# Forward pass of a two-layer encoder with feed-forward, mixer and attention stages

A Trainium2 kernel in Tile, and a series of changes to it. Each change is traced through the code, then its result is given.

The kernel keeps 256 rows of 1024 activations in two SBUF tiles `h` and passes them through feed-forward, mixer, feed-forward and `second` stages. `Stream` loads the weights in order on the sync queue and splits each piece into a high and a low F32R part, and `mm3` adds three TensorE products per chunk in PSUM. While `block` runs a projection it calls `slot()`, which first runs deferred closures that have become due and then steps generators for convolution and attention from `work` and `filler`. The Python issue order fixes which write each read sees, and the framework derives all semaphores and tile slots from it. A final RMS normalisation of `h` is sent to `out`.

## The inputs

The reference program's inputs, by name, type and shape:

~~~text
x: float32 [1, 256, 1024]
ffn1_pre_g: float32 [2, 1024]
ffn1_post_g: float32 [2, 1024]
ffn1_w_gate: float32 [2, 1024, 2816]
ffn1_w_up: float32 [2, 1024, 2816]
ffn1_w_down: float32 [2, 2816, 1024]
mix_pre_g: float32 [2, 1024]
mix_post_g: float32 [2, 1024]
w_in: float32 [2, 1024, 9736]
a_conv_w: float32 [2, 3, 512]
a_w_out: float32 [2, 512, 1024]
b_conv_w: float32 [2, 31, 512]
b_conv_b: float32 [2, 512]
b_ln_g: float32 [2, 512]
b_ln_b: float32 [2, 512]
b_w_out: float32 [2, 512, 1024]
c_lam_q1: float32 [2, 64]
c_lam_k1: float32 [2, 64]
c_lam_q2: float32 [2, 64]
c_lam_k2: float32 [2, 64]
c_subln_g: float32 [2, 128]
c_w_out: float32 [2, 512, 1024]
d_forget_b: float32 [2, 8]
d_w_out: float32 [2, 512, 1024]
w_o: float32 [2, 1024, 1024]
ffn2_pre_g: float32 [2, 1024]
ffn2_post_g: float32 [2, 1024]
ffn2_w_gate: float32 [2, 1024, 2816]
ffn2_w_up: float32 [2, 1024, 2816]
ffn2_w_down: float32 [2, 2816, 1024]
norm_g_2: float32 [2, 1024]
w_in_2: float32 [2, 1024, 2656]
a_q_norm_2: float32 [2, 64]
a_k_norm_2: float32 [2, 64]
b_sink_2: float32 [2, 6]
c_q_norm_2: float32 [2, 192]
c_kv_norm_2: float32 [2, 128]
c_w_uq_2: float32 [2, 192, 384]
c_w_ukv_2: float32 [2, 128, 512]
w_out_2: float32 [2, 1024, 1024]
final_g_2: float32 [1024]
~~~

## The kernel

This version passes the check below. Parts that the changes do not touch are left out, as marked.

~~~python
import math
import concourse.bass as bass
import concourse.tile as tile
from concourse import mybir
from concourse._compat import with_exitstack
F32 = mybir.dt.float32
F32R = mybir.dt.float32r
BF16 = mybir.dt.bfloat16
AF = mybir.ActivationFunctionType
ALU = mybir.AluOpType
AX = mybir.AxisListType
PSUM = bass.MemoryType.PSUM
P = 128
DM = 1024
SEQ = 256
NTB = SEQ // P
KD = DM // P
DFF = 2816
DEPTH = 2
EPS = 1e-6
NEG = -1.0e30
BIG = 3.0e38
SUB_COLS = 1024
N_RAW = 4
N_SUB = 8
RATE = 0.8
WINDOW = 4
BRANCHES = ["a", "d", "b", "c"]
GATE_OFF = {"a": 5640, "b": 5640 + DM, "c": 5640 + 2 * DM, "d": 5640 + 3 * DM}
FF_PANELS = [(i * 512, 512) for i in range(DFF // 512)]
FF_LAST = (DFF // 512 * 512, DFF % 512)
MIX_PANELS = {
    "ac": (512, 512), "ax": (1024, 512), "ab": (0, 512), "bg": (2048, 512), "ba": (1536, 512),
    "dv": (5120, 512), "dq": (4096, 512), "dk": (4608, 512), "cq": (2560, 512), "ck": (3072, 512), "cv": (3584, 512),
}
TWO_PANELS = {
    "c1": (2048, 352), "aqk": (0, 512), "avg": (512, 512), "cg": (2400, 256), "bqk": (1024, 512), "bvg": (1536, 512),
}
OUT_ORDER = [6, 7, 0, 1, 2, 3, 4, 5]
class Stream:
    def __init__(self, nc, raw_p, sub_p):
        self.nc, self.raw_p, self.sub_p = nc, raw_p, sub_p
        self.subs = []
        self.first = {}
        self.chunks = {}
        self.raw = {}
        self.pair = {}
        self.next_raw = 0
        self.next_sub = 0
        self.used = 0
        self.free = 0
    def plan(self, key, parts, chunks, order=None):
        n = sum(c for _, c in parts)
        order = order or list(range(chunks))
        ks = 1 if order != sorted(order) else max(1, min(chunks, SUB_COLS // n))
        self.first[key] = (len(self.subs), ks)
        self.chunks[key] = chunks
        for i in range(0, chunks, ks):
            self.subs.append((parts, order[i], min(ks, chunks - i), n))
    def _load(self, j):
        parts, k0, ks, n = self.subs[j]
        t = self.raw_p.tile([P, SUB_COLS], F32, tag="raw", name="raw")
        v = t[:, : ks * n].rearrange("p (k n) -> p k n", n=n)
        c = 0
        for src, m in parts:
            rows = src[k0 * P : (k0 + ks) * P, :]
            self.nc.sync.dma_start(out=v[:, :, c : c + m], in_=rows.rearrange("(k p) n -> p k n", p=P))
            c += m
        self.raw[j] = t
    def load(self, upto):
        while self.next_raw <= min(upto, len(self.subs) - 1):
            self._load(self.next_raw)
            self.next_raw += 1
    def _split(self):
        j = self.next_sub
        self.next_sub += 1
        self.load(j + N_RAW - 1)
        _, _, ks, n = self.subs[j]
        src = self.raw.pop(j)[:, : ks * n]
        hi = self.sub_p.tile([P, SUB_COLS], F32R, tag="whi", name="whi")
        lo = self.sub_p.tile([P, SUB_COLS], F32R, tag="wlo", name="wlo")
        self.nc.scalar.copy(hi[:, : ks * n], src)
        self.nc.vector.tensor_tensor(out=lo[:, : ks * n], in0=src, in1=hi[:, : ks * n].bitcast(F32), op=ALU.subtract)
        self.pair[j] = (hi, lo)
    def ahead(self):
        while self.next_sub < min(self.free + N_SUB, len(self.subs)):
            self._split()
        self.free = self.used
    def get(self, key, k):
        f, ks = self.first[key]
        j = f + k // ks
        while self.next_sub <= j:
            self._split()
        n = self.subs[j][3]
        hi, lo = self.pair[j]
        o = (k % ks) * n
        return hi[:, o : o + n], lo[:, o : o + n]
    def done(self, key, k):
        f, ks = self.first[key]
        j = f + k // ks
        if (k + 1) % ks == 0 or k + 1 == self.chunks[key]:
            assert j == self.used
            self.pair.pop(j)
            self.used = j + 1
@with_exitstack
def encoder_kernel(ctx, tc, I, C, out, upto=None):
    nc = tc.nc
    V, S, G, T = nc.vector, nc.scalar, nc.gpsimd, nc.tensor
    def pool(name, bufs, space=None):
        if space is None:
            return ctx.enter_context(tc.tile_pool(name=name, bufs=bufs))
        return ctx.enter_context(tc.tile_pool(name=name, bufs=bufs, space=space))
    W = Stream(nc, pool("raw", N_RAW), pool("sub", N_SUB))
# ... lines 114 to 128 left out
    def t2(nm, w=512, dt=F32):
        return t2_p.tile([P, w], dt, tag="t2", name=nm)
    def small(nm, w=1):
        return s_p.tile([P, w], F32, tag=nm, name=nm)
    def tb(t):
        return slice(t * P, (t + 1) * P)
    def acc_ps(nm):
        return ps_acc.tile([P, 512], F32, tag="acc", name=nm)
    def mm_ps():
        return ps_mm.tile([P, 512], F32, tag="mm", name="mm")
    nhalf = c_p.tile([P, 8], F32, name="nhalf")
    V.memset(nhalf, -0.5)
    ident = c_p.tile([P, P], F32, name="ident")
    h = [h_p.tile([P, DM], F32, name=f"h{t}") for t in range(NTB)]
    def cols(w, c0, n):
        return (w[:, c0 : c0 + n], n)
    def plan_ffn(l, w):
        g, u, d = I[f"ffn{w}_w_gate"][l], I[f"ffn{w}_w_up"][l], I[f"ffn{w}_w_down"][l]
        for i, (c0, n) in enumerate(FF_PANELS):
            W.plan((l, w, "g", i), [cols(g, c0, n)], KD)
            W.plan((l, w, "u", i), [cols(u, c0, n)], KD)
        W.plan((l, w, "gu"), [cols(g, *FF_LAST), cols(u, *FF_LAST)], KD)
        W.plan((l, w, "d"), [cols(d, 0, DM)], DFF // P)
    for l in range(DEPTH):
        plan_ffn(l, 1)
        for nm, (c0, n) in MIX_PANELS.items():
            W.plan((l, "m", nm), [cols(I["w_in"][l], c0, n)], KD)
        for b in BRANCHES:
            for i in range(2):
                W.plan((l, "m", "g" + b, i), [cols(I["w_in"][l], GATE_OFF[b] + 512 * i, 512)], KD)
                W.plan((l, "m", "o" + b, i), [cols(I[b + "_w_out"][l], 512 * i, 512)], 4)
        W.plan((l, "m", "wo"), [cols(I["w_o"][l], 0, DM)], KD)
        plan_ffn(l, 2)
    for l in range(DEPTH):
        for nm, (c0, n) in TWO_PANELS.items():
            W.plan((l, "s", nm), [cols(I["w_in_2"][l], c0, n)], KD)
        W.plan((l, "s", "wo"), [cols(I["w_out_2"][l], 0, DM)], KD, order=OUT_ORDER)
    clock = [0]
    later = []
    work = []
    filler = []
    purse = [0.0]
    ready = set()
    def defer(fn, d=3):
        later.append((clock[0] + d, fn))
    def step(q, w):
        try:
            cost, d = next(w[2])
            w[0] = clock[0] + d
            return cost
        except StopIteration:
            q.remove(w)
            return 0.0
    def start(name, gens):
        work.extend([0, name, g] for g in gens)
    def slot():
# ... lines 185 to 187 left out
        later[:] = [x for x in later if x[0] > clock[0]]
        for _, fn in due:
            fn()
        purse[0] = min(purse[0] + RATE, 2 * RATE)
        for w in list(work[:WINDOW]):
            if purse[0] > 0 and w[0] <= clock[0]:
                purse[0] -= step(work, w)
        while filler and purse[0] > 0:
            purse[0] -= step(filler, filler[0])
    def finish(name):
        for q in (filler, work):
            while True:
                mine = [w for w in q if w[1] == name][:WINDOW]
                if not mine:
                    break
                for w in mine:
                    step(q, w)
    def flush():
        while later:
            later.pop(0)[1]()
    def bcast(src, n, pl, tag):
        t = pl.tile([P, n], F32, tag=tag, name=tag)
        nc.sync.dma_start(out=t, in_=src.partition_broadcast(P))
        return t
    def rpow(ms, w=1, tag="rstd", n=1.0, more=None):
        m = small(tag + "m", w)
        if more is not None:
            V.tensor_scalar(out=m, in0=ms, scalar1=more, scalar2=EPS, op0=ALU.add, op1=ALU.add)
        else:
            V.tensor_scalar(out=m, in0=ms, scalar1=1.0 / n, scalar2=EPS, op0=ALU.mult, op1=ALU.add)
        r = small(tag, w)
        G.tensor_tensor(out=r, in0=m, in1=nhalf[:, :w], op=ALU.pow)
        return r
    def sumsq(src, w, scale=1.0, acc=None):
        j = t2("junk", DM, BF16)
        if acc is None:
            acc = small("ss")
        S.activation(j[:, :w], src, AF.Square, scale=scale, accum_out=acc)
        return acc
    def tr_ps():
        return ps_tr.tile([P, 512], F32, tag="tr", name="tr")
    def tr(p, src, n=4, w=P):
        for i in range(n):
            T.transpose(p[:w, i * P : (i + 1) * P], src[:, i * w : (i + 1) * w], ident)
    def c3(p, n):
        return p[:, : n * P].rearrange("p (c t) -> p c t", t=P)
    def heads(x, nh):
        return x.rearrange("p (h d) -> p h d", h=nh)
    def split_ps(p, hi, lo, scale=None):
        if scale is None:
            S.copy(hi, p)
            V.tensor_tensor(out=lo, in0=p, in1=hi.bitcast(F32), op=ALU.subtract)
        else:
            S.activation(hi, p, AF.Copy if isinstance(scale, float) else AF.Identity, scale=scale)
            V.scalar_tensor_tensor(out=lo, in0=p, scalar=scale, in1=hi.bitcast(F32), op0=ALU.mult, op1=ALU.subtract)
    def pair8(nm):
        return [b8_p.tile([P, KD, SEQ], F32R, tag="b8", name=nm + x) for x in "hl"] + [set()]
    def pair4(nm):
        t = b8_p.tile([P, 2, 4, SEQ], F32R, tag="b8", name=nm)
        return [t[:, 0], t[:, 1], set()]
    def to_T(src, X, t, c0=0, n=4, scale=None):
        p = tr_ps()
        tr(p, src, n)
        split_ps(c3(p, n), X[0][:, c0 : c0 + n, tb(t)], X[1][:, c0 : c0 + n, tb(t)], scale)
        X[2].update((c, t) for c in range(c0, c0 + n))
    def to_T32(src, dst, t):
        p = tr_ps()
        tr(p, src, 4)
        S.copy(dst[:, :, tb(t)], c3(p, 4))
    def start_norm(gvec):
        gB = bcast(gvec, DM, g_p, "g")
        X = pair8("u")
        rs = {}
        def go(t, d):
            x = x4_p.tile([P, DM], F32, tag="x4", name="xg")
            for i in range(2):
                sl = slice(i * 512, (i + 1) * 512)
                V.tensor_tensor(out=x[:, sl], in0=h[t][:, sl], in1=gB[:, sl], op=ALU.mult)
                fn = lambda sl=sl, i=i: to_T(x[:, sl], X, t, c0=4 * i)
                if d:
                    defer(fn, d + i)
                else:
                    fn()
            rs[t] = rpow(sumsq(h[t], DM, scale=1.0 / 32), tag=f"rs{t}")
        return X, rs, go
    def first_norm(gvec):
        g8 = c_p.tile([KD, P], F32, name="g8")
        nc.sync.dma_start(out=g8, in_=gvec.rearrange("(k p) -> k p", p=P))
        nc.sync.dma_start(out=ident, in_=C["ident"])
        gT = c_p.tile([P, KD], F32, name="gT")
        X = pair8("u")
        rs = {}
        def prep():
            p = tr_ps()
            T.transpose(p[:, 0:KD], g8, ident[:KD, :KD])
            V.tensor_copy(gT, p[:, 0:KD])
        def go(t):
            for c0 in (0, 4):
                p = tr_ps()
                tr(p, h[t][:, c0 * P : (c0 + 4) * P])
                for c in range(4):
                    k = c0 + c
                    split_ps(p[:, tb(c)], X[0][:, k, tb(t)], X[1][:, k, tb(t)], gT[:, k : k + 1])
                    X[2].add((k, t))
            rs[t] = rpow(sumsq(h[t], DM, scale=1.0 / 32), tag=f"rs{t}")
        return X, rs, prep, go
    def start_final():
        gB = bcast(I["final_g_2"], DM, g_p, "g")
        def go(t, d):
            x = x4_p.tile([P, DM], F32, tag="x4", name="xf")
            ms = []
            for i in range(2):
                sl = slice(i * 512, (i + 1) * 512)
                V.tensor_tensor(out=x[:, sl], in0=h[t][:, sl], in1=gB[:, sl], op=ALU.mult)
                ms.append(sumsq(h[t][:, sl], 512, scale=1.0 / 32, acc=small(f"ss{i}")))
            r = rpow(ms[0], tag="fin", more=ms[1])
            for i in range(2):
                sl = slice(i * 512, (i + 1) * 512)
                if i == 0:
                    S.activation(x[:, sl], x[:, sl], AF.Identity, scale=r)
                else:
                    V.tensor_scalar(out=x[:, sl], in0=x[:, sl], scalar1=r, scalar2=None, op0=ALU.mult)
                (nc.sync if i == 0 else nc.scalar).dma_start(out=out[0, tb(t), sl], in_=x[:, sl])
        return None, None, go
    def mm3(outs, X, xk, t, key, k, first, last, extra=None):
        wh, wl = W.get(key, k)
        assert (xk, t) in X[2]
        c = 0
        cuts = []
        for o in outs:
            cuts.append((o, wh[:, c : c + o.shape[-1]], wl[:, c : c + o.shape[-1]]))
            c += o.shape[-1]
        if extra:
            cuts.append((extra[0], extra[1][:, xk], extra[2][:, xk]))
        for o, a, b in cuts:
            T.matmul(o, lhsT=X[0][:, xk, tb(t)], rhs=a, start=first, stop=False)
            T.matmul(o, lhsT=X[0][:, xk, tb(t)], rhs=b, start=False, stop=False)
        for o, a, _ in cuts:
            T.matmul(o, lhsT=X[1][:, xk, tb(t)], rhs=a, start=False, stop=last)
        if t == NTB - 1:
            W.done(key, k)
    def block(key, X, n, t, evac, nk=KD, extra=None):
        p = mm_ps()
        if extra:
            p2 = tr_ps()[:, : extra[0].shape[-1]]
        for k in range(nk):
            mm3([p[:, :n]], X, k, t, key, k, k == 0, k == nk - 1, (p2, *extra) if extra else None)
            if k % 2 == 1 and k < nk - 1:
                slot()
        evac(t, (p, p2) if extra else p)
        slot()
    def panels(jobs, X, nk=KD):
        for t in range(NTB):
            for key, n, evac in jobs:
                block(key, X, n, t, evac, nk)
    def panel(key, X, n, evac, nk=KD, extra=None):
        for t in range(NTB):
            block(key, X, n, t, evac, nk, extra)
# ... lines 346 to 360 left out
    def post(acc, t, gB, scale):
        ms = [sumsq(acc[i], 512, scale=1.0 / 32, acc=small(f"ss{i}")) for i in range(2)]
        r = rpow(ms[0], tag="post", more=ms[1])
        x = x4_p.tile([P, DM], F32, tag="x4", name="xp")
        for i in range(2):
            sl = slice(i * 512, (i + 1) * 512)
            V.scalar_tensor_tensor(out=x[:, sl], in0=acc[i], scalar=r, in1=gB[:, sl], op0=ALU.mult, op1=ALU.mult)
            V.scalar_tensor_tensor(out=h[t][:, sl], in0=x[:, sl], scalar=scale, in1=h[t][:, sl], op0=ALU.mult, op1=ALU.add)
    def sandwich(key, XK, nk, tail, pg, scale, nxt):
        state = nxt()
        for t, acc in wide(key, XK, nk, tail):
            post(acc, t, pg, scale)
            if state:
                state[2](t, 5)
        return state
    def ffn(l, w, U, rs, nxt):
        pg = bcast(I[f"ffn{w}_post_g"][l], DM, g_p, "g")
        H = [pair8("ht") for _ in range(3)]
        jobs = []
        for i, (c0, n) in enumerate(FF_PANELS):
            sg = {}
            def ev_g(t, p, sg=sg):
                sg[t] = t2("sg")
                S.activation(sg[t], p, AF.Silu, scale=rs[t])
            def ev_u(t, p, sg=sg, i=i):
                x = t2("hx")
                V.scalar_tensor_tensor(out=x, in0=p, scalar=rs[t], in1=sg[t], op0=ALU.mult, op1=ALU.mult)
                defer(lambda: to_T(x, H[i // 2], t, c0=4 * (i % 2)))
            jobs += [((l, w, "g", i), n, ev_g), ((l, w, "u", i), n, ev_u)]
        def ev_gu(t, p):
            x = t2("sgu")
            S.activation(x[:, :256], p[:, :256], AF.Silu, scale=rs[t])
            V.scalar_tensor_tensor(out=x[:, 256:], in0=p[:, 256:], scalar=rs[t], in1=x[:, :256], op0=ALU.mult, op1=ALU.mult)
            defer(lambda: to_T(x[:, 256:], H[2], t, c0=4, n=2), 4)
        n0 = 0 if (l, w) == (0, 1) else 2
        panels(jobs[:n0], U)
        for k, n, ev in jobs[n0:]:
            panel(k, U, n, ev)
        panel((l, w, "gu"), U, 512, ev_gu)
        return sandwich((l, w, "d"), lambda k: (H[k // KD], k % KD), DFF // P, 6, pg, 0.5, nxt)
    def mixer(l, U, rs, tab, nxt):
        lam_init = 0.8 - 0.6 * math.exp(-0.3 * l)
        def key(*a):
            return (l, "m") + a
        def scaled(dst, p, t):
            S.activation(dst, p, AF.Identity, scale=rs[t])
        pg = bcast(I["mix_post_g"][l], DM, g_p, "g")
        fb = bcast(I["d_forget_b"][l], 8, l_p, "fb")
        sub_g = l_p.tile([P, 1], F32, tag="subg", name="subg")
        nlam = l_p.tile([P, 1], F32, tag="nlam", name="nlam")
        cw = l_p.tile([P, 4, 37], F32, tag="cw", name="cw")
# ... lines 412 to 414 left out
        for src, n in ((I["b_conv_w"][l], 31), (I["b_conv_b"][l : l + 1], 1), (I["b_ln_g"][l : l + 1], 1), (I["b_ln_b"][l : l + 1], 1), (I["a_conv_w"][l], 3)):
            nc.sync.dma_start(out=rows[r0 : r0 + n, :], in_=src)
            r0 += n
        nc.sync.dma_start(out=sub_g, in_=I["c_subln_g"][l].rearrange("(p o) -> p o", o=1))
        lv = t2("lamv", 256).rearrange("p (i d) -> p i d", i=4)
        for i, nm in enumerate(("q1", "k1", "q2", "k2")):
            nc.sync.dma_start(out=lv[:, i, :], in_=I["c_lam_" + nm][l].partition_broadcast(P))
        def vectors():
            p = tr_ps()
            for c in range(4):
                T.transpose(p[:, c * P : c * P + 37], rows[:37, c * P : (c + 1) * P], ident[:37, :37])
            V.tensor_copy(cw, c3(p, 4)[:, :, 0:37])
            for t in range(NTB):
                hrs[t] = small(f"hrs{t}")
                V.tensor_scalar(out=hrs[t], in0=rs[t], scalar1=0.5, scalar2=None, op0=ALU.mult)
            V.tensor_scalar(out=sub_g, in0=sub_g, scalar1=1.0 - lam_init, scalar2=None, op0=ALU.mult)
            lj = t2("lamj", 64)
            ls2 = small("lams", 2)
            for i in range(2):
                V.tensor_tensor_reduce(lj, lv[:, 2 * i, :], lv[:, 2 * i + 1, :], 1.0, 0.0, ALU.mult, ALU.add, ls2[:, i : i + 1])
            return ls2
        st = {}
        yp = y_p.tile([P, 4, SEQ + 2], F32, tag="y", name="yp")
        G.memset(yp[:, :, 0:2], 0.0)
        def ev_ac(t, p):
            st["ac", t] = t2("ac")
            scaled(st["ac", t], p, t)
        def to_y(x, y, o, t):
            q = tr_ps()
            tr(q, x)
            S.copy(y[:, :, o + t * P : o + (t + 1) * P], c3(q, 4))
        def ev_ax(t, p):
            x = t2("pa")
            V.scalar_tensor_tensor(out=x, in0=p, scalar=rs[t], in1=st.pop(("ac", t)), op0=ALU.mult, op1=ALU.mult)
            defer(lambda: to_y(x, yp, 2, t))
        ca = x4_p.tile([P, 4, SEQ], F32, tag="x4", name="ca")
        def conv_a():
            for c in range(4):
                V.tensor_scalar(out=ca[:, c], in0=yp[:, c, 0:SEQ], scalar1=cw[:, c, 34:35], scalar2=None, op0=ALU.mult)
                for j in (1, 2):
                    V.scalar_tensor_tensor(out=ca[:, c], in0=yp[:, c, j : j + SEQ], scalar=cw[:, c, 34 + j : 35 + j], in1=ca[:, c], op0=ALU.mult, op1=ALU.add)
                yield 0.8, 0
        OT = {}
        def ev_ab(t, p):
            x = t2("ab")
            scaled(x, p, t)
            def fn():
                if t == 0:
                    finish("conv_a")
                    OT["a"] = pair4("at")
                q = tr_ps()
                tr(q, x)
                f = c3(t2("af"), 4)
                V.tensor_tensor(out=f, in0=c3(q, 4), in1=ca[:, :, tb(t)], op=ALU.mult)
                hi, lo = OT["a"][0][:, :, tb(t)], OT["a"][1][:, :, tb(t)]
                S.copy(hi, f)
                V.tensor_tensor(out=lo, in0=f, in1=hi.bitcast(F32), op=ALU.subtract)
                OT["a"][2].update((c, t) for c in range(4))
            defer(fn)
        panels([(key("ac"), 512, ev_ac), (key("ax"), 512, ev_ax)], U)
        ls2 = vectors()
        slot()
        start("conv_a", [conv_a()])
        panel(key("ab"), U, 512, ev_ab)
        slot()
        yb = y_p.tile([P, 4, SEQ + 30], F32, tag="y", name="yb")
        G.memset(yb[:, :, 0:30], 0.0)
        def ev_bg(t, p):
            st["bg", t] = t2("bg")
            S.activation(st["bg", t], p, AF.Sigmoid, scale=rs[t])
        def ev_ba(t, p):
            x = t2("ba")
            V.scalar_tensor_tensor(out=x, in0=p, scalar=rs[t], in1=st.pop(("bg", t)), op0=ALU.mult, op1=ALU.mult)
            defer(lambda: to_y(x, yb, 30, t))
        panel(key("bg"), U, 512, ev_bg)
        panel(key("ba"), U, 512, ev_ba)
        def conv_b():
            cb = x4_p.tile([P, 4, SEQ], F32, tag="x4", name="cb")
            for c in range(4):
                V.tensor_scalar(out=cb[:, c], in0=yb[:, c, 0:SEQ], scalar1=cw[:, c, 0:1], scalar2=cw[:, c, 31:32], op0=ALU.mult, op1=ALU.add)
                for j in range(1, 31):
                    V.scalar_tensor_tensor(out=cb[:, c], in0=yb[:, c, j : j + SEQ], scalar=cw[:, c, j : j + 1], in1=cb[:, c], op0=ALU.mult, op1=ALU.add)
                    yield 0.33, 0
            start("b", [norm_b(cb, t) for t in range(NTB)])
        def norm_b(cb, t):
            p = tr_ps()
            for c in range(4):
                T.transpose(p[:, c * P : (c + 1) * P], cb[:, c, tb(t)], ident)
            bs = small("bst", 6)
            V.bn_stats(out=bs, in_=p)
            mv = small("bmv", 2)
            V.bn_aggr(out=mv, in_=bs)
            r = rpow(mv[:, 1:2], tag="ln")
            x = t2("lnx")
            V.tensor_scalar(out=x, in0=p, scalar1=mv[:, 0:1], scalar2=r, op0=ALU.subtract, op1=ALU.mult)
            yield 1.4, 4
            q = tr_ps()
            tr(q, x)
            v = t2("lnv")
            for c in range(4):
# ... lines 515 to 524 left out
        dcv = b8_p.tile([P, 2, NTB, 512], F32, tag="b8", name="dcv")
        dqk = b8_p.tile([P, 2, 4, SEQ], F32, tag="b8", name="dqk")
        T8 = b8_p.tile([P, 8, SEQ], F32, tag="b8", name="T8")
        diag = tab["mask"].unsqueeze(1).to_broadcast([P, 8, P])
        z8 = {}
        wf32 = l_p.tile([P, KD, 8], F32, tag="wf32", name="wf32")
        nc.sync.dma_start(out=wf32, in_=I["w_in"][l][:, 5632:5640].rearrange("(k p) n -> p k n", p=P))
        wf = l_p.tile([P, 2, KD, 8], F32R, tag="wf", name="wf")
# ... lines 533 to 554 left out
        def cums():
            pc = tr_ps()
            T.matmul(pc[:8, 0:SEQ], lhsT=z8[0][0], rhs=tab["tri"], start=True, stop=False)
            T.matmul(pc[:8, P:SEQ], lhsT=z8[1][0], rhs=tab["tri"][:, 0:P], start=False, stop=True)
            c8 = t2("c8")
            S.activation(c8[:8, 0:SEQ], pc[:8, 0:SEQ], AF.Copy, scale=-8.0)
            scr = dram_p.tile([8, SEQ], F32, tag="scr", name="scr")
            nc.gpsimd.dma_start(out=scr, in_=c8[:8, 0:SEQ])
            nc.gpsimd.dma_start(out=T8, in_=scr.rearrange("h t -> (h t)").partition_broadcast(P).rearrange("p (h t) -> p h t", h=8))
            G.tensor_tensor(out=T8[:, :, P:SEQ], in0=T8[:, :, P:SEQ], in1=diag, op=ALU.add)
            defer(lambda: have.update(("T8", t) for t in range(NTB)), 6)
        have = set()
        def ev_T(dst, nm):
            def ev(t, p):
                x = t2("qk")
                scaled(x, p, t)
                def fn():
                    to_T32(x, dst, t)
                    have.add((nm, t))
                defer(fn)
            return ev
        def wait(*names):
            while not {(n, t) for n in names for t in range(NTB)} <= have:
                yield 0.0, 1
        panel(key("dv"), U, 512, ev_dv, extra=(wf[:, 0], wf[:, 1]))
        filler.append([0, "b", conv_b()])
        panel(key("dq"), U, 512, ev_T(dqk[:, 0], "dq"))
        panel(key("dk"), U, 512, ev_T(dqk[:, 1], "dk"))
        def logits(qk, pairs, qb, nk):
            L = [heads(acc_ps("L"), 2) for _ in range(2)]
            for j, c in enumerate(pairs):
                for i in range(2):
                    pr = slice(64 * i, 64 * i + 64)
                    T.matmul(L[i][:, j, :nk], lhsT=qk[pr, 0, c, tb(qb)], rhs=qk[pr, 1, c, 0:nk], start=True, stop=True)
            return L
        def soft(L, bias, e, nm, sm):
            V.tensor_tensor_reduce(e, L, bias, -0.125, BIG, ALU.add, ALU.min, nm)
            S.activation(e, e, AF.Exp, scale=-1.0, bias=nm, accum_out=sm)
        def attn_d(qb, cg, sh):
            yield from wait("dq", "dk", "T8")
            yield 0.0, 1
            nb = qb + 1
            nk = P * nb
            if cg == 0:
                if qb == 0:
                    G.tensor_tensor(out=T8[:, :, 0:P], in0=T8[:, :, 0:P], in1=diag, op=ALU.add)
                sh["sm"] = small(f"dsm{qb}", 8)
            sm = sh["sm"]
            L = logits(dqk, (cg, cg + 1), qb, nk)
            nm = small("dnm", 4)
            es = [heads(t2("de"), 2) for _ in range(2)]
            for j in range(2):
                for i in range(2):
                    hh = 2 * (cg + j) + i
                    soft(L[i][:, j, :nk], T8[:, hh, :nk], es[j][:, i, :nk], nm[:, 2 * j + i : 2 * j + i + 1], sm[:, hh : hh + 1])
            yield 0.7 * nb, 3
            eTs = []
            for j in range(2):
                pt = tr_ps()
                for i in range(2):
                    for kb in range(nb):
                        T.transpose(pt[:, tb(i * nb + kb)], es[j][:, i, tb(kb)], ident)
                eT = t2("det")
                S.copy(eT[:, : 2 * nk], pt[:, : 2 * nk])
                eTs.append(eT)
                yield 0.0, 1
            yield 0.0, 1
            if cg == 0:
                sh["o"] = acc_ps("do")
            o = sh["o"]
            for j in range(2):
                for i in range(2):
                    hh = 2 * (cg + j) + i
                    v = slice(hh * 64, (hh + 1) * 64)
                    for kb in range(nb):
                        T.matmul(o[:, v], lhsT=eTs[j][:, tb(i * nb + kb)], rhs=dcv[:, 0, kb, v], start=kb == 0, stop=kb == nb - 1)
            if cg == 0:
                return
            r = small("drs", 8)
            V.reciprocal(out=r, in_=sm)
            x = t2("dx")
# ... lines 636 to 644 left out
        cqk = b8_p.tile([P, 2, 4, SEQ], F32, tag="b8", name="cqk")
        panel(key("cq"), U, 512, ev_T(cqk[:, 0], "cq"))
        panel(key("ck"), U, 512, ev_T(cqk[:, 1], "ck"))
        def attn_c(qb, h0, sh):
            yield from wait("cq", "ck")
            yield 0.0, 1
            nb = qb + 1
            nk = P * nb
            L = logits(cqk, (h0, h0 + 1), qb, nk)
# ... lines 654 to 674 left out
            S.copy(eT[:, : 2 * nk], pt[:, : 2 * nk])
            yield from wait("cv")
            yield 0.0, 2
            if h0 == 0:
# ... lines 679 to 699 left out
        def ev_cv(t, p):
            scaled(dcv[:, 1, t, :], p, t)
            have.add(("cv", t))
        panel(key("cv"), U, 512, ev_cv)
        M = None
        MT = None
        for b in BRANCHES:
            for i in range(2):
                sl = slice(512 * i, 512 * (i + 1))
                gt = {}
                def ev_gate(t, p):
                    gt[t] = t2("gate")
                    S.activation(gt[t], p, AF.Tanh, scale=hrs[t])
                def ev_out(t, p):
                    m = M[:, t, sl]
                    if b == BRANCHES[0]:
                        V.scalar_tensor_tensor(out=m, in0=gt[t], scalar=1.0, in1=p, op0=ALU.add, op1=ALU.mult)
                    else:
                        V.scalar_tensor_tensor(out=gt[t], in0=gt[t], scalar=1.0, in1=p, op0=ALU.add, op1=ALU.mult)
                        (V if b == BRANCHES[-1] else G).tensor_tensor(out=m, in0=m, in1=gt[t], op=ALU.add)
                    if b == BRANCHES[-1]:
                        defer(lambda m=m, i=i: to_T(m, MT, t, c0=4 * i, scale=0.5), 3)
# ... lines 722 to 724 left out
                if b == BRANCHES[0] and i == 0:
                    M = b8_p.tile([P, NTB, DM], F32, tag="b8", name="merged")
                if b == BRANCHES[-1] and i == 0:
                    MT = pair8("mt")
                panel(key("o" + b, i), OT[b], 512, ev_out, nk=4)
        return sandwich(key("wo"), lambda k: (MT, k), KD, 6, pg, 1.0, nxt)
    def second(l, U, rs, tab, nxt):
        def key(*a):
            return (l, "s") + a
        def scaled(dst, p, t):
            S.activation(dst, p, AF.Identity, scale=rs[t])
        lt = g_p.tile([P, DM], F32, tag="g", name="ltab")
# ... lines 737 to 744 left out
        sk = l_p.tile([P, 6], F32, tag="sk", name="sk")
        nsk = l_p.tile([P, 6], F32, tag="nsk", name="nsk")
        nc.sync.dma_start(out=sk, in_=I["b_sink_2"][l].partition_broadcast(P))
        wu = y_p.tile([P, 1280], F32, tag="y", name="wu")
# ... lines 749 to 778 left out
        qk_s = [b8_p.tile([P, 8, SEQ], F32R, tag="b8", name="qks") for _ in range(2)]
        k_lo = [t2_p.tile([P, 2, SEQ], F32R, tag="t2", name="klo") for _ in range(2)]
        c_T = b8_p.tile([P, 2, 4, SEQ], F32, tag="b8", name="cT")
        vv = v_p.tile([P, NTB, 512], F32, tag="vv", name="vv")
        gg = b8_p.tile([P, NTB, DM], F32, tag="b8", name="gg")
        have = set()
        def ev_c1(t, p):
# ... lines 786 to 793 left out
            def up():
                q = tr_ps()
                T.transpose(q[:, 0:P], n[:, 0:P], ident)
                T.transpose(q[:64, P : 2 * P], n[:, P:192], ident)
                T.transpose(q[:, 2 * P : 3 * P], n[:, 192:320], ident)
                nT = t2("nT")
                V.tensor_copy(nT[:64, 0 : 3 * P], q[:64, 0 : 3 * P])
                V.tensor_copy(nT[64:P, 0:P], q[64:P, 0:P])
                V.tensor_copy(nT[64:P, 2 * P : 3 * P], q[64:P, 2 * P : 3 * P])
                defer(lambda: up2(nT), 3)
            def up2(nT):
# ... lines 805 to 815 left out
                defer(lambda: fin(qt, kt), 5)
            def fin(qt, kt):
                for i, x in enumerate((qt, kt)):
                    q = tr_ps()
                    for hh in range(4):
                        T.transpose(q[:96, tb(hh)], x[:, hh, :], ident)
                    S.copy(c_T[:96, i, :, tb(t)], c3(q, 4)[:96])
                have.add(("c", t))
            defer(up, 6)
        def stack(p, qs, kl, t):
            A, B = slice(0, 64), slice(64, P)
            for g, (r, o) in enumerate(((A, B), (B, A))):
                S.copy(qs[r, 4 * g : 4 * g + 4, tb(t)], p[r])
                S.copy(qs[o, 4 * g + 3, tb(t)], p[r, 3])
                hi = qs[r, 4 * g : 4 * g + 4, tb(t)].bitcast(F32)
                V.tensor_tensor(out=qs[o, 4 * g : 4 * g + 3, tb(t)], in0=p[r, 0:3], in1=hi[:, 0:3], op=ALU.subtract)
                for x in (r, o):
                    V.tensor_tensor(out=kl[x, g, tb(t)], in0=p[r, 3], in1=hi[:, 3], op=ALU.subtract)
        def ev_qk(i):
            def ev(t, p):
                z = t2("zq")
                scaled(z, p, t)
# ... lines 838 to 850 left out
                rope(heads(d[:, 384:512], 2), heads(z[:, 384:512], 2), *tk, 2, ng)
                def fin():
                    p = tr_ps()
                    tr(p, d, 4)
                    stack(c3(p, 4), qk_s[i], k_lo[i], t)
                    have.add(("ab"[i], t))
                defer(fin, 8 if i == 0 else 6)
            return ev
        def gate(t, p, o, n):
            th = t2("th")
            S.activation(th[:, :n], p, AF.Tanh, scale=hrs[t])
            V.scalar_tensor_tensor(out=gg[:, t, o : o + n], in0=th[:, :n], scalar=1.0, in1=p, op0=ALU.add, op1=ALU.mult)
        def ev_vg(i):
            def ev(t, p):
                scaled(vv[:, t, P * i : P * (i + 1)], p[:, 0:P], t)
                gate(t, p[:, P:512], 384 * i, 384)
                have.add(("ab"[i] + "v", t))
            return ev
        def ev_cg(t, p):
            gate(t, p[:, :256], 768, 256)
            have.add(("cv", t))
        O = []
        def attn(nm_, qb, banks, nh, sh, qk, scale, c0, vsl, mask=None, sink=False):
# ... lines 874 to 880 left out
            L = [heads(acc_ps("L"), 2) for _ in banks]
# ... lines 882 to 943 left out
        def ab_qk(i):
            def qk(hh):
                g, j = divmod(hh, 3)
                return qk_s[i][:, 4 * g + j, :], (qk_s[i][:, 4 * g + 3, :], k_lo[i][:, g, :])
            return qk
        SIX = ([[0, 1]], [[2, 3]], [[4, 5]])
        def branch(nm_, groups, *a, **k):
            nh = sum(len(b) for g in groups for b in g)
            for qb in range(2):
                sh = {}
                start(nm_, [attn(nm_, qb, g, nh, sh, *a, **k) for g in groups])
        panels([(key("c1"), 352, ev_c1), (key("aqk"), 512, ev_qk(0))], U)
        branch("c", ([[0, 1]], [[2, 3]]), lambda hh: (c_T[:96, 0, hh, :], (c_T[:96, 1, hh, :],)), 96.0**-0.5, 6, lambda hh: 256 + 64 * hh)
        branch("a", SIX, ab_qk(0), 0.125, 0, lambda hh: 64 * (hh // 3))
        panel(key("avg"), U, 512, ev_vg(0))
        panel(key("cg"), U, 256, ev_cg)
        panel(key("bqk"), U, 512, ev_qk(1))
        branch("b", SIX, ab_qk(1), 0.125, 3, lambda hh: P + 64 * (hh // 3), mask=tab["win"], sink=True)
        panel(key("bvg"), U, 512, ev_vg(1))
        finish("c")
        finish("a")
        state = nxt()
        accs = {}
        def outs(t, n0, n1):
            if n0 == 0:
                accs[t] = [mm_ps() if t == 0 else acc_ps("acc") for _ in range(2)]
            for n in range(n0, n1):
                mm3(accs[t], O, OUT_ORDER[n], t, key("wo"), n, n == 0, n == KD - 1)
                slot()
        for t in range(NTB):
            outs(t, 0, 5)
        finish("b")
        for t in range(NTB):
            if l == DEPTH - 1 and t == NTB - 1:
                for i in range(2):
                    for n in range(5, KD):
                        wh, wl = W.get(key("wo"), n)
                        k, sl = OUT_ORDER[n], slice(512 * i, 512 * (i + 1))
                        assert (k, t) in O[2]
                        T.matmul(accs[t][i], lhsT=O[0][:, k, tb(t)], rhs=wh[:, sl], start=False, stop=False)
                        T.matmul(accs[t][i], lhsT=O[0][:, k, tb(t)], rhs=wl[:, sl], start=False, stop=False)
                        T.matmul(accs[t][i], lhsT=O[1][:, k, tb(t)], rhs=wh[:, sl], start=False, stop=n == KD - 1)
                for n in range(5, KD):
                    W.done(key("wo"), n)
            else:
                outs(t, 5, KD)
            for i in range(2):
                sl = slice(512 * i, 512 * (i + 1))
                V.tensor_tensor(out=h[t][:, sl], in0=h[t][:, sl], in1=accs[t][i], op=ALU.add)
            if state:
                state[2](t, 3)
        return state
    def store():
        for t in range(NTB):
            nc.sync.dma_start(out=out[0, tb(t), :], in_=h[t])
    def tables(names, nm):
        ct = ct_p.tile([P, 1408], F32, tag="ctab", name=nm)
        o = 0
        for t_, k, n in names:
            tab[t_] = ct[:, o : o + k * n]
            nc.sync.dma_start(out=tab[t_], in_=C[t_])
            if k > 1:
                tab[t_] = tab[t_].rearrange("p (k n) -> p k n", k=k)
            o += k * n
    tab = {}
    def norm_of(nm, l):
        return lambda: start_norm(I[nm][l])
    stages = []
    for l in range(DEPTH):
        stages += [("f1_%d" % l, "ffn1_pre_g", l), ("mx_%d" % l, "mix_pre_g", l), ("f2_%d" % l, "ffn2_pre_g", l)]
    for l in range(DEPTH):
        stages.append(("s_%d" % l, "norm_g_2", l))
    stages.append(("final", None, None))
    W.load(0)
    U, rs, prep, go = first_norm(I["ffn1_pre_g"][0])
    nc.sync.dma_start(out=h[0], in_=I["x"][0, tb(0), :])
    W.load(1)
    nc.sync.dma_start(out=h[1], in_=I["x"][0, tb(1), :])
    W.load(N_RAW - 1)
    prep()
    for t in range(NTB):
        go(t)
    state = (U, rs)
    for (nm, _, l), (nx, pre, l2) in zip(stages, stages[1:]):
        nxt = (lambda: None) if upto == nm else norm_of(pre, l2) if pre else start_final
        if nm == "f1_0":
            tables((("alibi", 4, SEQ), ("mask", 1, P), ("tri", 1, SEQ)), "tab1")
        if nm == "s_0":
            tables((("win", 2, SEQ), ("ax_cos", 2, 64), ("ax_sin", 2, 64), ("r1_cos", 2, 64), ("r1_sin", 2, 64), ("ml_cos", 2, 32), ("ml_sin", 2, 32)), "tab2")
        if nm[0] == "f":
            state = ffn(l, int(nm[1]), state[0], state[1], nxt)
        elif nm[0] == "m":
            state = mixer(l, state[0], state[1], tab, nxt)
        else:
            state = second(l, state[0], state[1], tab, nxt)
        if upto == nm:
            store()
            return
def constants():
    import numpy as np
    f = np.float32
    q, k = np.arange(P)[:, None], np.arange(P)[None, :]
    ident = np.eye(P, dtype=f)
    mask = np.where(k <= q, 0.0, 8.0 * NEG).astype(f)
    tri = np.concatenate([(k >= q).astype(f), np.ones((P, P), f)], axis=1)
    dist = (q + P) - np.arange(SEQ)[None, :]
    alibi = np.zeros((P, 4, SEQ), f)
    for i in range(4):
        slope = 2.0 ** (-8.0 / 4 * (i + 1))
        alibi[:, i, :] = np.where(dist >= 0, -8.0 * slope * dist, 8.0 * NEG)
    win = np.zeros((P, 2, SEQ), f)
    win[:, 0, P:] = np.where(k <= q, 0.0, 8.0 * NEG)
    win[:, 1, :P] = np.where(k >= q, 0.0, 8.0 * NEG)
    def rope(pos, dim):
        inv = f(10000.0) ** (-np.arange(0, dim, 2, dtype=f) / f(dim))
        ang = pos.astype(f)[:, None] * inv[None, :].astype(f)
        c, s = np.cos(ang.astype(f)), np.sin(ang.astype(f))
        return np.concatenate([c, c], 1).astype(f), np.concatenate([-s, s], 1).astype(f)
    def lay(a):
        return np.ascontiguousarray(a.reshape(NTB, P, -1).transpose(1, 0, 2).reshape(P, -1)).astype(f)
    t = np.arange(SEQ)
    rc, rs = rope(t // 64, 32)
    cc, cs = rope(t % 64, 32)
    r1c, r1s = rope(t, 64)
    mc, ms = rope(t, 32)
    return {
        "ident": ident, "mask": mask, "tri": tri, "alibi": alibi.reshape(P, -1), "win": win.reshape(P, -1),
        "ax_cos": lay(np.concatenate([rc, cc], 1)), "ax_sin": lay(np.concatenate([rs, cs], 1)),
        "r1_cos": lay(r1c), "r1_sin": lay(r1s), "ml_cos": lay(mc), "ml_sin": lay(ms),
    }
def kernel(**inputs):
# ... lines 1075 to 1081 left out
    def dram(name, a):
        a = _np.ascontiguousarray(a)
        arrays[name] = a
        return nc.dram_tensor(name, a.shape, _mybir.dt.from_np(a.dtype), kind="ExternalInput").ap()
# ... lines 1086 to 1088 left out
    out = nc.dram_tensor("out_0_dram", shape, _mybir.dt.from_np(_np.dtype("float32")), kind="ExternalOutput").ap()
# ... lines 1090 to 1094 left out
~~~

## The check

Each version is built for the chip and then run in the instruction-level simulator with its race detector on. The run must end, and the outputs must be finite and agree with the reference within bounds. A version can fail by a data race (a PSUM bank conflict among them), a semaphore race, a deadlock, NaN or inf, wrong values, a read of memory that it has not written, or a refusal by the build. The simulator fills memory that was never written with NaN and refuses most reads of bytes that still belong to an earlier tile. Tile gives a tile its slot at its first write; tiles of one tag take their slots in the order in which the code first writes them, while other ready work may be reordered; a deadlock over slots is found when the kernel is built.

## Change 1, to the kernel above

~~~diff
--- before.py
+++ after.py
@@ -24,7 +24,7 @@
 N_RAW = 4
 N_SUB = 8
 RATE = 0.8
-WINDOW = 4
+WINDOW = 2
 BRANCHES = ["a", "d", "b", "c"]
 GATE_OFF = {"a": 5640, "b": 5640 + DM, "c": 5640 + 2 * DM, "d": 5640 + 3 * DM}
 FF_PANELS = [(i * 512, 512) for i in range(DFF // 512)]
@@ -392,10 +392,9 @@
             S.activation(x[:, :256], p[:, :256], AF.Silu, scale=rs[t])
             V.scalar_tensor_tensor(out=x[:, 256:], in0=p[:, 256:], scalar=rs[t], in1=x[:, :256], op0=ALU.mult, op1=ALU.mult)
             defer(lambda: to_T(x[:, 256:], H[2], t, c0=4, n=2), 4)
-        n0 = 0 if (l, w) == (0, 1) else 2
-        panels(jobs[:n0], U)
-        for k, n, ev in jobs[n0:]:
-            panel(k, U, n, ev)
+        panels(jobs[:2], U)
+        for j in jobs[2:]:
+            panel(*j[:1], U, *j[1:])
         panel((l, w, "gu"), U, 512, ev_gu)
         return sandwich((l, w, "d"), lambda k: (H[k // KD], k % KD), DFF // P, 6, pg, 0.5, nxt)
     def mixer(l, U, rs, tab, nxt):
@@ -974,19 +973,7 @@
             outs(t, 0, 5)
         finish("b")
         for t in range(NTB):
-            if l == DEPTH - 1 and t == NTB - 1:
-                for i in range(2):
-                    for n in range(5, KD):
-                        wh, wl = W.get(key("wo"), n)
-                        k, sl = OUT_ORDER[n], slice(512 * i, 512 * (i + 1))
-                        assert (k, t) in O[2]
-                        T.matmul(accs[t][i], lhsT=O[0][:, k, tb(t)], rhs=wh[:, sl], start=False, stop=False)
-                        T.matmul(accs[t][i], lhsT=O[0][:, k, tb(t)], rhs=wl[:, sl], start=False, stop=False)
-                        T.matmul(accs[t][i], lhsT=O[1][:, k, tb(t)], rhs=wh[:, sl], start=False, stop=n == KD - 1)
-                for n in range(5, KD):
-                    W.done(key("wo"), n)
-            else:
-                outs(t, 5, KD)
+            outs(t, 5, KD)
             for i in range(2):
                 sl = slice(512 * i, 512 * (i + 1))
                 V.tensor_tensor(out=h[t][:, sl], in0=h[t][:, sl], in1=accs[t][i], op=ALU.add)
@@ -1039,6 +1026,12 @@
         if upto == nm:
             store()
             return
+    gB = bcast(I["final_g_2"], DM, g_p, "g")
+    for t in range(NTB):
+        r = rpow(sumsq(h[t], DM, scale=1.0 / 32), tag="fin")
+        x = x4_p.tile([P, DM], F32, tag="x4", name="xf")
+        V.scalar_tensor_tensor(out=x, in0=h[t], scalar=r, in1=gB, op0=ALU.mult, op1=ALU.mult)
+        nc.sync.dma_start(out=out[0, tb(t), :], in_=x)
 def constants():
     import numpy as np
     f = np.float32
~~~

This change lowers `WINDOW` to 2, runs the first two `ffn` panels interleaved in every layer, closes the last `second` stage with plain `outs` calls, and appends a final normalisation that writes `out` after the stage loop. Two things are to be checked: whether generators sharing `sh` still advance in a workable order under `WINDOW`, and whether the appended writes leave the right values in `out` beside those of `start_final`.

`start` appends generators to `work` in list order; `slot()` steps a prefix of length `WINDOW` from the head, and `finish` does the same among the generators of one name. In `attn_d` all generators pass the same yields with the same delays up to the `return` for `cg == 0`, so when a younger one is due its elder is due or further on, and the elder is served first. `WINDOW = 2` shortens the prefix without reordering it. `wait` tests `have`, which `ev_T` and `cums` fill through `defer`, and the `cg == 0` generator returns without needing its partner. No printed wait needs a generator outside the window.

`start_final` still supplies the last `nxt`. Its `go` adds two half sums of `(h/32)²`; the appended code takes one sum over 1024 columns. Both add `EPS`, raise to -0.5 and multiply by `h` and `final_g_2`, and neither writes `h`. The page "DMA: Bandwidth & Descriptors" of the Trainium skill says that the ordering a kernel author has between two DMAs is the completion semaphore; the framework tracks write-after-write and places it. The later rows equal the earlier ones up to rounding.

The interleaved pair holds 2 × 4 weight pieces, and `N_SUB` is 8.

Verdict: it passes the check.

Result: the version passed the check.

## Change 2, on top of change 1

~~~diff
--- before.py
+++ after.py
@@ -270,45 +270,6 @@
                     fn()
             rs[t] = rpow(sumsq(h[t], DM, scale=1.0 / 32), tag=f"rs{t}")
         return X, rs, go
-    def first_norm(gvec):
-        g8 = c_p.tile([KD, P], F32, name="g8")
-        nc.sync.dma_start(out=g8, in_=gvec.rearrange("(k p) -> k p", p=P))
-        nc.sync.dma_start(out=ident, in_=C["ident"])
-        gT = c_p.tile([P, KD], F32, name="gT")
-        X = pair8("u")
-        rs = {}
-        def prep():
-            p = tr_ps()
-            T.transpose(p[:, 0:KD], g8, ident[:KD, :KD])
-            V.tensor_copy(gT, p[:, 0:KD])
-        def go(t):
-            for c0 in (0, 4):
-                p = tr_ps()
-                tr(p, h[t][:, c0 * P : (c0 + 4) * P])
-                for c in range(4):
-                    k = c0 + c
-                    split_ps(p[:, tb(c)], X[0][:, k, tb(t)], X[1][:, k, tb(t)], gT[:, k : k + 1])
-                    X[2].add((k, t))
-            rs[t] = rpow(sumsq(h[t], DM, scale=1.0 / 32), tag=f"rs{t}")
-        return X, rs, prep, go
-    def start_final():
-        gB = bcast(I["final_g_2"], DM, g_p, "g")
-        def go(t, d):
-            x = x4_p.tile([P, DM], F32, tag="x4", name="xf")
-            ms = []
-            for i in range(2):
-                sl = slice(i * 512, (i + 1) * 512)
-                V.tensor_tensor(out=x[:, sl], in0=h[t][:, sl], in1=gB[:, sl], op=ALU.mult)
-                ms.append(sumsq(h[t][:, sl], 512, scale=1.0 / 32, acc=small(f"ss{i}")))
-            r = rpow(ms[0], tag="fin", more=ms[1])
-            for i in range(2):
-                sl = slice(i * 512, (i + 1) * 512)
-                if i == 0:
-                    S.activation(x[:, sl], x[:, sl], AF.Identity, scale=r)
-                else:
-                    V.tensor_scalar(out=x[:, sl], in0=x[:, sl], scalar1=r, scalar2=None, op0=ALU.mult)
-                (nc.sync if i == 0 else nc.scalar).dma_start(out=out[0, tb(t), sl], in_=x[:, sl])
-        return None, None, go
     def mm3(outs, X, xk, t, key, k, first, last, extra=None):
         wh, wl = W.get(key, k)
         assert (xk, t) in X[2]
@@ -1001,18 +962,16 @@
     for l in range(DEPTH):
         stages.append(("s_%d" % l, "norm_g_2", l))
     stages.append(("final", None, None))
+    nc.sync.dma_start(out=h[0], in_=I["x"][0, tb(0), :])
+    state = norm_of("ffn1_pre_g", 0)()
+    nc.sync.dma_start(out=ident, in_=C["ident"])
     W.load(0)
-    U, rs, prep, go = first_norm(I["ffn1_pre_g"][0])
-    nc.sync.dma_start(out=h[0], in_=I["x"][0, tb(0), :])
-    W.load(1)
     nc.sync.dma_start(out=h[1], in_=I["x"][0, tb(1), :])
     W.load(N_RAW - 1)
-    prep()
     for t in range(NTB):
-        go(t)
-    state = (U, rs)
+        state[2](t, 0)
     for (nm, _, l), (nx, pre, l2) in zip(stages, stages[1:]):
-        nxt = (lambda: None) if upto == nm else norm_of(pre, l2) if pre else start_final
+        nxt = norm_of(pre, l2) if pre and upto != nm else (lambda: None)
         if nm == "f1_0":
             tables((("alibi", 4, SEQ), ("mask", 1, P), ("tri", 1, SEQ)), "tab1")
         if nm == "s_0":
~~~

This change removes `first_norm` and `start_final`, opens the kernel with the ordinary `start_norm`, and leaves the final normalisation to the code after the stage loop. Two things are to be checked: whether `h[t]` and `ident` are loaded ahead of their first reads in `state[2](t, 0)`, and whether the last `second` stage, given a `nxt` that returns None, leaves `h` complete for the code that writes `out`.

`dma_start(out=h[0], ...)`, the broadcast of `gB` inside `start_norm`, the load of `ident` and the load of `h[1]` are all issued before the loop that calls `state[2](t, 0)`. In `go`, VectorE multiplies `h[t]` by `gB`, and because `d` is 0 each `fn()` runs at once: `to_T` transposes with `ident`, splits into `X` and records its four chunks in `X[2]`. Every read follows its load in issue order, so the framework makes it wait for the DMA. After two calls all eight chunks are recorded for both `t`, and the `assert` in `mm3` holds in the first `ffn`.

For `s_1` the next stage is `("final", None, None)`, so `pre` is None and `nxt` returns None. In `second` the additions into `h[t][:, sl]` stand outside `if state:`; two values of `t` times two halves cover both tiles. With `upto` None the loop ends without `store()`. The code after it reads the finished `h[t]` for the sum and the product, and sends `tb(0)` and `tb(1)`, all 256 rows, to `out`.

Verdict: it passes the check.

Result: the version passed the check.

## Change 3, on top of change 2

~~~diff
--- before.py
+++ after.py
@@ -985,12 +985,6 @@
         if upto == nm:
             store()
             return
-    gB = bcast(I["final_g_2"], DM, g_p, "g")
-    for t in range(NTB):
-        r = rpow(sumsq(h[t], DM, scale=1.0 / 32), tag="fin")
-        x = x4_p.tile([P, DM], F32, tag="x4", name="xf")
-        V.scalar_tensor_tensor(out=x, in0=h[t], scalar=r, in1=gB, op0=ALU.mult, op1=ALU.mult)
-        nc.sync.dma_start(out=out[0, tb(t), :], in_=x)
 def constants():
     import numpy as np
     f = np.float32
~~~

This change deletes the block after the stage loop that normalises `h` with `final_g_2` and sends the result to `out`. Two things are to be checked: whether some remaining instruction writes every row of `out` when `upto` is None, and whether the `nxt` of the last `second` stage, together with its `if state:` test, supplies the final normalisation.

`out` has 256 rows of 1024 columns. In the version it starts from, the block after the stage loop issued `nc.sync.dma_start(out=out[0, tb(t), :], in_=x)` for both values of `t`, and that covered every row. The other code that addresses `out` is `store()`, which the loop calls only under `if upto == nm:`. With `upto` None that test is false for each of the eight stages that the loop runs, so neither `store()` nor the `return` is reached, and the function now ends with the loop.

The last pair of stages is `s_1` and `("final", None, None)`. There `pre` is None, so `nxt` is `(lambda: None)`. In `second`, `state = nxt()` gives None, `if state:` is false, and only the additions into `h[t][:, sl]` take place. The finished activations remain in SBUF, without normalisation and without a DMA to DRAM.

The simulator fills memory that was never written with NaN, and that filling is what `out` delivers. A chip would deliver whatever the buffer held before, which is just as wrong.

Verdict: it produces NaN or inf.

Result: the version produced NaN or inf.

~~~text
output 0 (1, 256, 1024): relative error nan (under 2e-2 is asked for); farthest at (0, 0, 0): nan for -0.8150809407234192; 262144 of 262144 elements are not finite
~~~

## Change 4, to the kernel above

~~~diff
--- before.py
+++ after.py
@@ -24,7 +24,7 @@
 N_RAW = 4
 N_SUB = 8
 RATE = 0.8
-WINDOW = 4
+WINDOW = 8
 BRANCHES = ["a", "d", "b", "c"]
 GATE_OFF = {"a": 5640, "b": 5640 + DM, "c": 5640 + 2 * DM, "d": 5640 + 3 * DM}
 FF_PANELS = [(i * 512, 512) for i in range(DFF // 512)]
@@ -169,7 +169,7 @@
     filler = []
     purse = [0.0]
     ready = set()
-    def defer(fn, d=3):
+    def defer(fn, d=4):
         later.append((clock[0] + d, fn))
     def step(q, w):
         try:
@@ -263,7 +263,9 @@
             for i in range(2):
                 sl = slice(i * 512, (i + 1) * 512)
                 V.tensor_tensor(out=x[:, sl], in0=h[t][:, sl], in1=gB[:, sl], op=ALU.mult)
-                fn = lambda sl=sl, i=i: to_T(x[:, sl], X, t, c0=4 * i)
+                def fn(sl=sl, i=i):
+                    with tc.high_priority():
+                        to_T(x[:, sl], X, t, c0=4 * i)
                 if d:
                     defer(fn, d + i)
                 else:
~~~

This change raises `WINDOW` to 8, lengthens the default delay of `defer` to 4, and issues the `to_T` calls of `start_norm` under `tc.high_priority()`. Two things are to be checked: whether both `to_y` calls that fill `yp` are issued before `conv_a` first reads it, and whether the `acc` slots suffice for the attention generators that the wider window lets run together.

Count one clock tick per `slot()`. A block of eight chunks calls it after k = 1, 3 and 5, runs `evac`, then calls it once more. Let `ev_ax` for `t` = 1 run at clock c: `to_y(x, yp, 2, t)` is now due at c + 4. The block's last slot is c + 1, the one after `vectors()` is c + 2, and `start("conv_a", [conv_a()])` enters the generator with due time 0. The first slot in `panel(key("ab"), ...)` is c + 3. In layer 0 the preceding `ffn` started no generator, so `purse` stands at its cap of 1.6 and `conv_a` is stepped there.

That step reads `yp[:, c, 0:SEQ]`, columns 0 to 255. The memset wrote 0 and 1, and `to_y` for `t` = 0 wrote 2 to 129. Columns 130 to 255 belong to the call still in `later`. Dependencies follow issue order, so nothing holds the read back; a chip would convolve leftover bytes as well.

The `acc` slots likely do not decide: each `attn_d` step reads its `L` tiles through `soft` itself.

Verdict: it reads memory that it has not written, or goes out of bounds.

Result: the version read memory that it had not written, or went out of bounds.

~~~text
RuntimeError: Attempt to read data for sbuf tensor yp_1678 (id: 308) accessed memory that's partially uninitialized
~~~
